# A change to a kernel

A Trainium2 kernel in raw Bass. Each change is traced through the code before it is run; then its result is given, and at the end why.

## The inputs

From the reference program:

~~~python
D_MODEL = 1024
BATCH = 1
SEQ = 256
DEPTH = 2
N_HEADS_MLA = 8
MLA_QK_NOPE = 64
MLA_QK_ROPE = 32
MLA_V = 64
MLA_Q_RANK = 768
MLA_KV_RANK = 256
MLA_QK = MLA_QK_NOPE + MLA_QK_ROPE
N_HEADS_SB = 8
SB_HEAD = 64
N_HEADS_MOBA = 8
MOBA_HEAD = 64
MOBA_BLOCK = 256
MOBA_TOPK = 3
MOBA_Q_CHUNK = 32
Q_BLOCK = 128
ROPE_THETA = 500000.0
PARTIAL_ROPE_DIM = MOBA_HEAD // 4
D_FF = 4 * D_MODEL
N_BRANCH = 3
EPS = 1e-6
NEG_INF = -1e30
W_MLA = N_HEADS_MLA * MLA_V
W_SB = N_HEADS_SB * SB_HEAD
W_MOBA = N_HEADS_MOBA * MOBA_HEAD
IN_SPLITS = (MLA_Q_RANK, MLA_KV_RANK, MLA_QK_ROPE, 3 * W_SB, 3 * W_MOBA, N_BRANCH * D_MODEL)
D_IN = sum(IN_SPLITS)
SPLIT_POINTS = [int(v) for v in np.cumsum(IN_SPLITS)[:-1]]
GRID_W = 64
CTX_LEN = 256
D_MIX = D_MODEL
W_F = D_MIX // 4
W_ATT = D_MIX // 4
W_CONV = D_MIX // 4
W_POOL = D_MIX // 4
HEAD_DIM = 64
N_HEADS = W_ATT // HEAD_DIM
N_KV_HEADS = N_HEADS // 2
GQA = N_HEADS // N_KV_HEADS
KV_DIM = N_KV_HEADS * HEAD_DIM
F_HEADS = 4
def setup_inputs(seed=0):
    out = dict(first_inputs(seed))
    for name, value in second_inputs(seed + 1).items():
        if name != "x":
            out[name + "_2"] = value
    return out
def setup_inputs(seed=0):
    import zlib
    import numpy as np
    out = dict(_drawn_inputs(seed))
    spreads = {}
    factors = {'norm1_g': 4.847,
     'q_norm_g': 8.0,
     'kv_norm_g': 8.0,
     'final_norm_g': 2.745,
     'ctx_2': 6.793,
     'b_mod_2': 2.819,
     'q_gain_2': 28.794,
     'k_gain_2': 29.594,
     'conv_b_2': 43.37,
     'pool_scale_2': 4.818}
    for name, (base, spread) in spreads.items():
        noise = np.random.default_rng([zlib.crc32(name.encode()), seed]).standard_normal(out[name].shape)
        drawn = base * np.exp(spread * noise) if base else spread * noise
        out[name] = __import__('jax').numpy.asarray(drawn.astype(out[name].dtype))
    for name, factor in factors.items():
        out[name] = (out[name] * factor).astype(out[name].dtype)
    return out
~~~

## The kernel

This version passes the check below. Parts that the changes do not touch are left out, as marked.

~~~python
from contextlib import ExitStack
from functools import partial
import numpy as np
import concourse.bass as bass
from concourse import mybir
F32 = mybir.dt.float32
F32R = mybir.dt.float32r
BF16 = mybir.dt.bfloat16
I32 = mybir.dt.int32
ACT = mybir.ActivationFunctionType
ALU = mybir.AluOpType
AX_X = mybir.AxisListType.X
# ... lines 13 to 18 left out
DEPTH = 2
HD = 64
# ... lines 21 to 25 left out
RAW = 5
CHUNK_RING = 3
SPLIT = 2
SLOT = KT * CW
# ... lines 30 to 39 left out
GB, WSB, GC, WMB, GA, WMLA, WOUT, FF = 22, 26, 28, 32, 34, 38, 40, 44
FF_ORDER = [("up", 0), ("up", 1), ("down", 0), ("up", 2), ("down", 1), ("up", 3), ("down", 2), ("down", 3)]
FF_STEPS = [(kind, q, c) for kind, q in FF_ORDER for c in range(4)]
N_CHUNKS = FF + len(FF_STEPS)
PAIR_STEP = [6, 8, 10, 12, 17, 19, 21, 23, 25, 27, 29, 31]
PAIR_LAG = 2
# ... lines 46 to 77 stand in the diff
SPREAD_STEP = 16
R_ADA, R_N1, R_N2, R_QN, R_KVN, R_MOD2 = 0, 48, 56, 64, 70, 72
N_ROWS = R_MOD2 + N_MOD2
GROUP_COLS = 16
def is_down(j):
    return j >= FF and FF_STEPS[j - FF][0] == "down"
# ... lines 84 to 91 left out
RING = [sum(units_of(i % N_CHUNKS) for i in range(g)) for g in range(DEPTH * N_CHUNKS + 1)]
DONE = [sum(max(1, units_of(i % N_CHUNKS)) for i in range(g)) for g in range(DEPTH * N_CHUNKS + 1)]
UP_NO = {FF + i: 4 * q + c for i, (kind, q, c) in enumerate(FF_STEPS) if kind == "up"}
DOWN_END = {q: FF + i + 1 for i, (kind, q, c) in enumerate(FF_STEPS) if kind == "down" and c == 3}
NORM1, NORM_Q, NORM_KV, NORM2 = range(4)
K_IDENT, K_ONES, K_TRI, K_BLK, K_PAST, K_NEG = (i * P for i in range(6))
# ... lines 98 to 129 left out
class Links:
    def __init__(self, engine, sem):
        self.engine, self.sem, self.n = engine, sem, 0
    def __call__(self, instruction):
        self.n += 1
        instruction.then_inc(self.sem, 1)
        self.engine.wait_ge(self.sem, self.n)
def row_products(pe, out, c, tiles, first, last):
    for j, (t, moving) in enumerate(tiles):
        product = pe.matmul(out[32 * j:32 * j + 32, :], c[:, t, :], moving, start=first, stop=last,
                            skip_group_check=True)
    return product
# ... lines 142 to 146 left out
class Memory:
# ... lines 148 to 153 left out
    def sem(self, name):
        s = self.stack.enter_context(self.nc.semaphore(f"{self.tag}_{name}"))
        self.sems.append(s)
        return s
# ... lines 158 to 167 left out
def first_layers(nc, a, keep):
    with ExitStack() as stack:
        m = Memory(nc, stack, "first")
        raw = [m.sb(f"raw{i}", [P, SLOT]) for i in range(RAW)]
# ... lines 172 to 212 left out
        start_ada = [raw[3][:], raw[4][:], raw[5], gate.rearrange("p k t -> p (k t)"), area[:, 12 * S:20 * S], raw[2][:],
                     raw[1][:], raw[3][:]]
        c_rows = area[0:3 * KT, 0:P]
        rows = [area[0:N_ROWS, (1 + l) * P:(2 + l) * P] for l in range(DEPTH)]
# ... lines 217 to 232 left out
        cols_ps = t_bank[0][:, 256:256 + DEPTH * N_ROWS]
        acc = [s_bank[0], s_bank[1], t_bank[0], o_bank]
        rows_ps = misc
        group_ps = misc[:, 0:GROUP_COLS]
        ssq = {n: (t_bank[1] if n in (NORM1, NORM2) else misc)[:, 0:S] for n in (NORM1, NORM_Q, NORM_KV, NORM2)}
        const_in, c_in, pos_in, rows_in = (m.sem(n) for n in ("const_in", "c_in", "pos_in", "rows_in"))
        x_in = m.sem("x_in")
        start_in = [m.sem(f"start_in{i}") for i in range(len(START_UNITS))]
        raw_in = [m.sem(f"raw_in{i}") for i in range(RAW + 1)]
        evacuated = [m.sem(f"evacuated{i}") for i in range(2)]
        x_turned, c_turned, c_expd, c_cleared, c_ready, cols_turned, cols_ready = (
            m.sem(n) for n in ("x_turned", "c_turned", "c_expd", "c_cleared", "c_ready", "cols_turned", "cols_ready"))
        pos_ready, pos_spread, ang_ready, sin_ready, table_ready = (
# ... lines 246 to 253 stand in the diff
        ident, ones = k[:, K_IDENT:K_IDENT + P], k[:, K_ONES:K_ONES + P]
        tri, past = k[:, K_TRI:K_TRI + P], k[:, K_PAST:K_PAST + P]
        eps_col = k[:, K_COL + COL_EPS:K_COL + COL_EPS + 1]
        one_col = k[:, K_ONES:K_ONES + 1]
        def diagonal(t):
# ... lines 259 to 279 stand in the diff
                return KT, QK
            if UQ <= j < UKV:
                return Q_RANK // P, 2 * QK
            if j == UKV:
                return KV_RANK // P, 1024
# ... lines 285 to 287 left out
        def source_of(j):
# ... lines 289 to 305 left out
            if j < FF:
                return "w_out", 0, (j - WOUT) * CW
            kind, q, c = FF_STEPS[j - FF]
            return ("w_ff1", 0, q * D + c * CW) if kind == "up" else ("w_ff2", q * D, c * CW)
# ... lines 310 to 312 left out
        def half_columns(g, half):
            nk, nc_ = shape_of(g % N_CHUNKS)
            n = nk // 2 * nc_
            return slice(half * n, half * n + n)
        def split_ahead(split, g, half):
            if g + SPLIT < DEPTH * N_CHUNKS:
                early = half_columns(g + SPLIT, 0).stop <= half_columns(g, 0).stop and units_of(g % N_CHUNKS) <= 2
# ... lines 320 to 322 left out
                    split(g + SPLIT, half)
        def landed(engine, item):
            buffer, n = place[item]
            engine.wait_ge(raw_in[buffer], 16 * (n + 1))
        def norms_before(j):
# ... lines 328 to 333 stand in the diff
            engine.wait_ge(evacuated[u % 2], u // 2 + 1)
        def pair_stage(j):
            return [(n, s) for s in (2, 1, 0) for n, at in enumerate(PAIR_STEP) if at + s * PAIR_LAG == j]
        def qkv(branch):
            return {SB: (sb_q, sb_k, sb_v), MB: (mb_q, mb_k, mb_v), MLA: (mla_q, mla_k, mla_v)}[branch]
# ... lines 339 to 344 left out
        rope_no = {j: n for n, j in enumerate(sorted(ropes))}
        def table(kind, which, lo, hi, n):
            t = {("mla", 0): keep.cos_mla, ("mla", 1): keep.sin_mla, ("mb", 0): keep.cos_mb,
                 ("mb", 1): keep.sin_mb}[kind, which]
            return t[lo:hi, :].rearrange("p (a t) -> p a t", a=1).broadcast_to([hi - lo, n, S])
        def split_high(act, g, half):
            landed(act, ("chunk", g))
# ... lines 352 to 356 left out
            c = half_columns(g, half)
            act.activation(w_hi[g % SPLIT][:, c], raw[g % CHUNK_RING][:, c], ACT.Copy).then_inc(hi_made, 1)
        def split_low(dve, g, half):
            dve.wait_ge(hi_made, 2 * g + half + 1)
            c = half_columns(g, half)
# ... lines 362 to 368 stand in the diff
        def group_columns(pe, n):
            pe.wait_ge(rows_copied, n + 1)
            sel = K_SEL + 4 if GROUPS[n][1] == "mod2" else K_SEL
            select_columns(pe, group_ps, row_sums, k[:, sel:sel + 4]).then_inc(columns_done, 1)
        def keep_group(dve, n):
            l, kind, g = GROUPS[n]
            dve.wait_ge(columns_done, n + 1)
            if kind == "mod2":
                picked = group_ps.rearrange("p (b h v) -> p h b v", b=4, h=2)
                kept = keep.mod2[:, l, 8 * g:8 * g + 8, :].rearrange("p (h b) v -> p h b v", h=2)
                bias = all_cols[:, l, R_MOD2 + 8 * g:R_MOD2 + 8 * g + 8].rearrange("p (h b) -> p h b", h=2)
                for v in range(2):
                    last = dve.tensor_tensor(kept[:, :, :, v], picked[:, :, :, v], bias, ALU.add)
            else:
                at = GROUP_COLS * g
# ... lines 384 to 389 stand in the diff
            link(dve.scalar_tensor_tensor(out=var[:], in0=var[:], scalar=-0.5, in1=rstd[:], op0=ALU.mult, op1=ALU.mult))
            link(dve.tensor_tensor(var[:], var[:], rstd[:], ALU.mult))
            link(dve.scalar_tensor_tensor(out=rstd[:], in0=var[:], scalar=1.5, in1=rstd[:], op0=ALU.add, op1=ALU.mult))
        def layer(l, next_x_ready):
            base = l * N_CHUNKS
            cols, mod = all_cols[:, l, :], all_mod[:, l, :]
            sq_ready, ssq_done, rstd_guess, ssq_used, full_ready, h_hi_made, h_ready = (
                m.sem(f"{n}{l}") for n in ("sq_ready", "ssq_done", "rstd_guess", "ssq_used", "full_ready", "h_hi_made", "h_ready"))
            lat_scaled, lat_hi_made, lat_ready = (m.sem(f"{n}{l}") for n in ("lat_scaled", "lat_hi_made", "lat_ready"))
            rope_swapped, rope_cos, rope_done, kpe_spread = (
                m.sem(f"{n}{l}") for n in ("rope_swapped", "rope_cos", "rope_done", "kpe_spread"))
            scores_done, second_done = (m.sem(f"{n}{l}") for n in ("scores_done", "second_done"))
            z_ready, max_ready, exp_ready, prob_ready = (
                m.sem(f"{n}{l}") for n in ("z_ready", "max_ready", "exp_ready", "prob_ready"))
            arg_ready, arg_exp, prob_t_ready, o_hi_made, o_ready = (
                m.sem(f"{n}{l}") for n in ("arg_ready", "arg_exp", "prob_t_ready", "o_hi_made", "o_ready"))
            gate_ready, merge_added, merged_hi, merged_ready = (
                m.sem(f"{n}{l}") for n in ("gate_ready", "merge_added", "merged_hi", "merged_ready"))
            ff_hi_made, ff_ready, x_ready = (m.sem(f"{n}{l}") for n in ("ff_hi_made", "ff_ready", "x_ready"))
            def tensor(pe):
                def products(j, outs, nk, first=None, frees=True, start=True, stop=True):
                    for t in range(nk):
                        if 2 * t in (0, nk):
                            pe.wait_ge(lo_made, 2 * (base + j) + 1 + (t > 0))
                        if first is not None:
                            pe.wait_ge(*first(t))
                        for n, (out, still, moving) in enumerate(outs):
                            pe.matmul(out, still[0](t), moving[0](t), start=start and t == n == 0, stop=False,
                                      skip_group_check=True)
                            pe.matmul(out, still[0](t), moving[1](t), start=False, stop=False,
                                      skip_group_check=True)
                            last = pe.matmul(out, still[1](t), moving[0](t), start=False,
                                             stop=stop and t == nk - 1, skip_group_check=True)
# ... lines 423 to 443 stand in the diff
                            pe.wait_ge(sq_ready, 4 * (norm == NORM2) + t // 2 + 1)
                        last = pe.matmul(ssq[norm], ones, sq[:, t, :], start=t == 0, stop=t == KT - 1)
                    last.then_inc(ssq_done, 1)
                def latent_squares(norm):
                    lo, hi = (0, 6) if norm == NORM_Q else (6, 8)
                    for t in range(lo, hi, 2):
                        wait_evacuated(pe, RING[base + QL + t // 2])
                    pe.wait_ge(ssq_used, norm)
                    pe.wait_ge(group_kept, groups_before(base + LAT_STEP[norm - NORM_Q]))
                    for t in range(lo, hi):
                        last = pe.matmul(ssq[norm], ones, sq[:, t, :], start=t == lo, stop=t == hi - 1)
                    last.then_inc(ssq_done, 1)
                def scores(n):
                    branch, pair = n // 4, n % 4
                    q, kk, _ = qkv(branch)
                    if pair == 0:
                        for j in {SB: range(QL), MB: range(MBV, UQ), MLA: ()}[branch]:
                            wait_evacuated(pe, RING[base + j])
                        if branch == MB:
                            pe.wait_ge(rope_done, rope_no[MBV - 1] + 1)
                        if branch == MLA:
                            for e in range(6):
                                wait_evacuated(pe, RING[base + UKV] + e)
# ... lines 467 to 532 left out
                def chunk(j):
# ... lines 534 to 559 left out
                    elif is_out(j):
# ... lines 561 to 565 left out
                    elif is_down(j):
                        _, q, c = FF_STEPS[j - FF]
# ... lines 568 to 570 left out
                    else:
                        first = None
                        if j in (0, FF):
                            first = lambda t: (h_ready, 8 * (j == FF) + t + 1)
# ... lines 575 to 579 left out
                for j in range(N_CHUNKS):
                    if j == FF:
                        sum_squares(NORM2)
                    for n, stage in pair_stage(j):
                        (scores, second_products, values)[stage](n)
                    if j == LAT_STEP[0]:
                        latent_squares(NORM_Q)
                    if j == LAT_STEP[1]:
# ... lines 588 to 597 stand in the diff
                    for t in range(0, KT, 2):
                        if norm == NORM2:
                            wait_evacuated(act, RING[base + WOUT + t // 2])
                        else:
                            act.wait_ge(x_ready, t // 2 + 1)
# ... lines 603 to 647 left out
                def evacuate(j):
                    if is_out(j) or WOUT <= j < FF or is_down(j):
                        return
                    for e in range(units_of(j)):
                        u = RING[base + j] + e
                        act.wait_ge(unit_done, DONE[base + j] + e + 1)
                        done, bank = evacuated[u % 2], dense[u % 2]
                        two = bank[:].rearrange("p (m t) -> p m t", m=2)
                        if j < SBV:
                            dst = (sb_q if j < SBK else sb_k)[:, 2 * (j % 2):2 * (j % 2) + 2, :]
                            act.activation(dst, two, ACT.Copy,
                                           scale=HEAD_SCALE if j < SBK else 1.0).then_inc(done, 1)
                        elif j in (SBV, SBV + 1, MBV, MBV + 1):
                            v, c = (sb_v, j - SBV) if j < QL else (mb_v, j - MBV)
                            act.activation(v[:, :, c * CW:(c + 1) * CW], two, ACT.Copy).then_inc(done, 1)
                        elif j == KPE:
                            act.activation(kpe[64:96, :], bank[64:96, 0:S], ACT.Copy).then_inc(done, 1)
                        elif j < KPE:
                            t = 2 * (j - QL)
                            act.activation(lat[:, t:t + 2, :], two, ACT.Copy)
                            act.activation(sq[:, t:t + 2, :], two, ACT.Square).then_inc(done, 1)
                        elif j < MBV:
                            act.activation(ropes[j][0], two, ACT.Copy,
                                           scale=HEAD_SCALE if j < MBK else 1.0).then_inc(done, 1)
                        elif j < UKV:
                            act.activation(mla_q[0:QK, 2 * (j - UQ):2 * (j - UQ) + 2, :], two[0:QK], ACT.Copy,
                                           scale=MLA_SCALE).then_inc(done, 1)
                        elif j == UKV and e < 4:
                            act.activation(mla_k[0:HD, 2 * e:2 * e + 2, :], two[0:HD], ACT.Copy).then_inc(done, 1)
                        elif j == UKV:
                            if e == 4:
                                act.wait_ge(kpe_spread, 1)
                            act.activation(mla_v[:, e - 4, :], bank[:], ACT.Copy).then_inc(done, 1)
                        elif j < WOUT:
                            t = 2 * ((j - GB) % 6)
                            if t == 0 and j > GB:
                                wait_evacuated(act, RING[base + j] - 1)
                            g = gate[:, t:t + 2, :]
                            act.activation(g, two, ACT.Exp, scale=-1.0).then_inc(done, 1)
# ... lines 687 to 689 left out
                        else:
                            n, (_, q, c) = UP_NO[j], FF_STEPS[j - FF]
                            act.activation(relu[n % 2], two, ACT.Relu).then_inc(done, 1)
# ... lines 693 to 696 left out
                            if c == 0 and q >= 2:
                                act.wait_ge(unit_done, DONE[base + DOWN_END[q - 2]])
# ... lines 699 to 727 left out
            def gpsimd(pool):
                for j in range(N_CHUNKS):
                    if j in ropes:
                        t, lo, hi, kind, _ = ropes[j]
                        n = t.shape[1]
                        pool.wait_ge(rope_swapped, rope_no[j] + 1)
                        pool.tensor_tensor(t, t, table(kind, 0, lo, hi, n), ALU.mult).then_inc(rope_cos, 1)
# ... lines 735 to 741 left out
                    if WMB <= j < GA or WMLA <= j < WOUT:
                        for e in range(2):
                            t = 4 * (j % 2) + 2 * e
                            wait_evacuated(pool, RING[base + j] + e)
                            pool.tensor_tensor(merged[:, t:t + 2, :], merged[:, t:t + 2, :], gated[:, t:t + 2, :],
                                               ALU.add).then_inc(merge_added, 1)
            def vector(dve, link):
# ... lines 749 to 753 left out
                def norm_x(n, norm):
                    if l or n:
                        rstd_end(norm, D)
                    dve.wait_ge(group_kept, GROUPS.index((l, "ada", 2 * n)) + 1)
# ... lines 758 to 787 left out
                def rope(j):
                    t, lo, hi, kind, swap = ropes[j]
                    n, no = t.shape[1], rope_no[j]
                    wait_evacuated(dve, RING[base + j])
# ... lines 792 to 796 left out
                    dve.tensor_tensor(t, t, other, ALU.add).then_inc(rope_done, 1)
# ... lines 798 to 834 left out
                def evacuate(j):
                    if j in ropes:
                        rope(j)
                    elif is_out(j):
                        first = {WSB: 0, WMB: 1, WMLA: 2}[j - j % 2]
                        dve.wait_ge(gate_ready, 4 * first + 4)
                        for e in range(2):
                            t, u = 4 * (j % 2) + 2 * e, RING[base + j] + e
                            dve.wait_ge(unit_done, DONE[base + j] + e + 1)
# ... lines 844 to 849 left out
                    elif WOUT <= j < FF:
                        u = RING[base + j]
                        dve.wait_ge(unit_done, DONE[base + j] + 1)
# ... lines 853 to 859 left out
                    elif is_down(j) and FF_STEPS[j - FF][1] == 3:
                        c = FF_STEPS[j - FF][2]
                        dve.wait_ge(unit_done, DONE[base + j + 1])
                        last = residual(2 * c, acc[c], 40)
                        if l + 1 < DEPTH:
                            last.then_inc(next_x_ready, 1)
                def residual(t, bank, gate_at):
                    for c in range(2):
                        last = dve.scalar_tensor_tensor(
                            out=keep.x[:, t + c, :], in0=bank[:, c * S:(c + 1) * S],
                            scalar=mod[:, gate_at + t + c:gate_at + t + c + 1], in1=keep.x[:, t + c, :],
                            op0=ALU.mult, op1=ALU.add)
# ... lines 872 to 876 left out
                for j in range(N_CHUNKS):
                    if j == FF:
# ... lines 879 to 881 left out
                    for n in groups_at(base + j, SELECT_LAG):
                        keep_group(dve, n)
                    if j == WOUT:
                        dve.wait_ge(group_kept, GROUPS.index((l, "ada", 1)) + 1)
                    split_ahead(partial(split_low, dve), base + j, 0)
                    evacuate(j)
                    split_ahead(partial(split_low, dve), base + j, 1)
                    for i, at in enumerate(LAT_STEP):
                        if at <= j <= at + 2:
                            (latent_root, latent_scale, latent_low)[j - at](NORM_Q + i)
                    if WMLA <= j < WOUT:
                        for e in range(2):
                            t = 4 * (j - WMLA) + 2 * e
                            dve.wait_ge(merged_hi, 2 * (j - WMLA) + e + 1)
# ... lines 896 to 901 stand in the diff
        first = layer(0, later[-1]["x_ready"])
        layers = [first, later]
        sq_ready, ssq_done, rstd_guess, ssq_used, x_ready = (
            first[-1][n] for n in ("sq_ready", "ssq_done", "rstd_guess", "ssq_used", "x_ready"))
        def const_col(c):
            return k[:, K_COL + c:K_COL + c + 1]
        with nc.Block() as block:
            @block.sync
            def _(sp):
                def load_start(i):
                    if i == 7:
                        sp.wait_ge(unit_summed, 1)
                    sp.dma_start(start_ada[i], a["w_ada"][0, i * P:(i + 1) * P, 0:SLOT]).then_inc(start_in[i], 16)
                def load(item):
# ... lines 916 to 923 stand in the diff
                        l, j = divmod(item[1], N_CHUNKS)
                        name, r0, c0 = source_of(j)
                        nk, ncol = shape_of(j)
                        src, dst = a[name][l, r0:r0 + nk * P, c0:c0 + ncol], view(raw[buffer], j)
                    else:
                        l, kind, i = item
                        if kind == "mod2" and buffer == RAW:
                            sp.wait_ge(values_done[l], 4 * MB + 4)
                        if kind == "mod2":
# ... lines 933 to 935 left out
                        dst = raw[buffer][:].rearrange("p (k c) -> p k c", k=2 if kind == "mod2" else 1)
                    sp.dma_start(dst, src.rearrange("(k p) c -> p k c", p=P)).then_inc(raw_in[buffer], 16)
                sp.dma_start(pos_i, a["positions"]).then_inc(pos_in, 16)
                for v, src in enumerate((a["c"][0], a["c_2"][0], a["c_ctx_2"])):
                    sp.dma_start(c_rows[v * KT:(v + 1) * KT, :], src.rearrange("(k p) -> k p", p=P)).then_inc(c_in, 16)
                sp.dma_start(k[:], a["consts1"]).then_inc(const_in, 16)
                for i in range(4):
                    load_start(i)
                sp.dma_start(x_tok, a["x"].rearrange("b (t p) d -> p (b t) d", p=P)).then_inc(x_in, 16)
                for l in range(DEPTH):
                    for name, at, n in (("b_ada", R_ADA, 48), ("norm1_g", R_N1, 8), ("norm2_g", R_N2, 8),
                                        ("q_norm_g", R_QN, 6), ("kv_norm_g", R_KVN, 2), ("b_mod_2", R_MOD2, N_MOD2)):
                        sp.dma_start(rows[l][at:at + n, :], a[name][l].rearrange("(k p) -> k p", p=P)).then_inc(
# ... lines 949 to 951 left out
                load(("chunk", 0))
                load_start(6)
                load_start(7)
                for item in stream[1:]:
                    load(item)
            @block.tensor
            def _(pe):
# ... lines 959 to 964 left out
                def start_unit(i):
                    pe.wait_ge(start_in[i], 16)
                    row_products(pe, rows_ps[:], keep.c_ada, [(i, start_ada[i][:, 512 * j:512 * j + 512]) for j in range(4)],
                                 i == 0, i == 7).then_inc(unit_summed, 1)
                pe.wait_ge(c_ready, 1)
# ... lines 970 to 979 left out
                pe.wait_ge(rows_in, 16 * 6 * DEPTH)
# ... lines 981 to 995 left out
            def _(act):
# ... lines 997 to 1013 left out
                act.activation(all_cols[:], cols_ps.rearrange("p (l r) -> p l r", l=DEPTH), ACT.Copy).then_inc(
# ... lines 1015 to 1027 left out
            def _(dve):
# ... lines 1029 to 1036 left out
                dve.tensor_tensor(keep.c_mod[:, :, 0:2], c_col[:, KT:3 * KT].rearrange("p (v k) -> p k v", v=2),
                                  c_ps[:, KT:3 * KT].rearrange("p (v k) -> p k v", v=2), ALU.mult).then_inc(c_ready, 1)
# ... lines 1039 to 1062 left out
            def _(pool):
                pool.memset(keep.c_ada[:], 0.0)
                pool.memset(keep.c_mod[:], 0.0).then_inc(c_cleared, 1)
# ... lines 1066 to 1075 left out
GRID_W = 64
# ... lines 1077 to 1080 left out
def constants_second():
# ... lines 1082 to 1085 left out
    at = np.where((i[:, None] % HD) < 32, n[None, :] // GRID_W, n[None, :] % GRID_W).astype(np.float32)
# ... lines 1087 to 1106 left out
def second_start(nc, a, keep, keep2):
    with ExitStack() as stack:
# ... lines 1109 to 1115 left out
        rows_in, ctx_in, const_in, turned, copied, cols_turned, cols_ready = (
            m.sem(n) for n in ("rows_in", "ctx_in", "const_in", "turned", "copied", "cols_turned", "cols_ready"))
        sq_ready, ssq_done, rstd_guess, act_link, dve_link = (
            m.sem(n) for n in ("sq_ready", "ssq_done", "rstd_guess", "act_link", "dve_link"))
# ... lines 1120 to 1122 left out
        with nc.Block() as block:
            @block.sync
            def _(sp):
                sp.dma_start(ctx_tok[:], a["ctx_2"].rearrange("b (t p) d -> p (b t) d", p=P)).then_inc(ctx_in, 16)
                for l in range(DEPTH):
                    at = l * N_ROWS2
# ... lines 1129 to 1137 left out
                sp.dma_start(rows[n_rows - KT:n_rows, :], a["final_norm_g"].rearrange("(k p) -> k p", p=P)).then_inc(
                    rows_in, 16)
                sp.dma_start(keep2.consts[:], a["consts2"]).then_inc(const_in, 16)
                sp.wait_ge(const_in, 16)
            @block.tensor
            def _(pe):
# ... lines 1144 to 1155 left out
                pe.wait_ge(rows_in, 16 * (8 * DEPTH + 1))
# ... lines 1157 to 1189 left out
def second_layer(nc, a, keep, keep2, l):
# ... lines 1191 to 1193 left out
    PARTS = SEQ2
    NH = 2 // PARTS
    with ExitStack() as stack:
        m = Memory(nc, stack, f"second{l}")
        raw = [m.sb(f"raw{i}", [P, KT, W2]) for i in range(RAW2)]
# ... lines 1199 to 1202 left out
        O_TILE = {0: 0, 1: 1, 6: 2, 7: 3, 2: 0, 3: 1, 4: 2, 5: 3}
# ... lines 1204 to 1237 left out
        small_in = m.sem("small_in")
        raw_in = [m.sem(f"raw_in{i}") for i in range(RAW2)]
        evacuated = [m.sem(f"evacuated{i}") for i in range(2)]
        hi_made, half_used, unit_done, blank, amp_ready, context_ready, pool_link = (
            m.sem(n) for n in ("hi_made", "half_used", "unit_done", "blank", "amp_ready", "context_ready", "pool_link"))
        lo_made = [m.sem(f"lo_made{i}") for i in range(2)]
        sq_ready, ssq_done, rstd_guess, ssq_used, full_ready, h_hi_made, h_ready = (
            m.sem(n) for n in ("sq_ready", "ssq_done", "rstd_guess", "ssq_used", "full_ready", "h_hi_made", "h_ready"))
        qk_scaled, qk_cos, qk_ready, k_moved = (m.sem(n) for n in ("qk_scaled", "qk_cos", "qk_ready", "k_moved"))
        qk_swapped = m.sem("qk_swapped")
        scores_done, second_done, values_done, max_ready, exp_ready, prob_ready, prob_t_ready, o_read = (
            m.sem(n) for n in ("scores_done", "second_done", "values_done", "max_ready", "exp_ready", "prob_ready",
                               "prob_t_ready", "o_read"))
        silu_soft, silu_log, silu_exp, result_ready, o_hi_made, o_ready = (
            m.sem(n) for n in ("silu_soft", "silu_log", "silu_exp", "result_ready", "o_hi_made", "o_ready"))
        act_link, dve_link = m.sem("act_link"), m.sem("dve_link")
        k = keep.consts
        k2 = keep2.consts
        ident, ones, blk = (k[:, c:c + P] for c in (K_IDENT, K_ONES, K_BLK))
# ... lines 1257 to 1262 left out
        units = parts("q") + (kv + parts("za") if ctx_out else parts("za") + kv)
# ... lines 1264 to 1310 left out
        def landed(engine, c):
            engine.wait_ge(raw_in[c % RAW2], 16 * (c // RAW2 + 1))
# ... lines 1313 to 1331 left out
        def result_part(key):
# ... lines 1333 to 1339 left out
            at = O_TILE[first + e * NH]
            return silu[gate][:, halves(e), 0:T], lambda part: (
                (own_hi, own_lo) if name == "zc" else (h_hi, h_lo))[part][:, at:at + NH, 0:T]
        with nc.Block() as block:
            @block.sync
            def _(sp):
                for c, i in enumerate(chunks):
                    if c >= RAW2:
                        for half in range(2):
                            wait_low(sp, c - RAW2, half)
# ... lines 1350 to 1353 left out
                    sp.dma_start(raw[c % RAW2][:], src.rearrange("(k p) c -> p k c", p=P)).then_inc(
                        raw_in[c % RAW2], 16)
                    if c == RAW2:
                        sp.dma_start(wf[:], a["w_fourier_2"][l].rearrange("(k p) c -> p k c", p=P)).then_inc(
                            small_in, 16)
                        sp.wait_ge(blank, 1)
# ... lines 1360 to 1364 left out
            def _(pe):
# ... lines 1366 to 1421 left out
                def unit(n):
# ... lines 1423 to 1440 left out
                    elif n in chunk_no:
# ... lines 1442 to 1444 left out
                        if name == "out":
                            if e == 0:
                                pe.wait_ge(o_ready, len(result_no))
                            at = e % PARTS
                        else:
                            at = e
# ... lines 1451 to 1478 left out
                    elif name == "fourier_seq":
                        for t in range(T // P):
                            wait_evacuated(pe, unit_no["fourier_head", t])
                        for i in range(NH):
                            for s in range(SEQ2):
                                for tt in range(TT):
                                    for part in range(2):
                                        at = K2_FN + (2 * tt + part) * S
# ... lines 1487 to 1512 left out
            def _(act):
                link = Links(act, act_link)
                def split(c, half):
# ... lines 1516 to 1522 left out
                    act.activation(w_hi[c % SPLIT][:, r, :], raw[c % RAW2][:, r, :], ACT.Copy).then_inc(hi_made, 1)
# ... lines 1524 to 1538 left out
                def high(key):
                    n = result_no[key]
                    part, place = result_part(key)
                    act.wait_ge(result_ready, n + 1)
                    act.activation(place(0), part, ACT.Copy).then_inc(o_hi_made, 1)
                def evacuate(n):
                    name, e = units[n]
                    bank, done = dense[n % 2], evacuated[n % 2]
# ... lines 1547 to 1647 left out
            def _(dve):
# ... lines 1649 to 1689 left out
                def head_norm(i):
                    lo, hi, w, _, unit = groups[i]
# ... lines 1692 to 1715 left out
                def low(key):
                    n = result_no[key]
                    part, place = result_part(key)
# ... lines 1719 to 1730 left out
                def evacuate(n):
                    name, e = units[n]
                    bank, done = dense[n % 2], evacuated[n % 2]
# ... lines 1734 to 1819 left out
        self.mod2 = m.sb("mod2", [P, DEPTH, N_MOD2, 2])
# ... lines 1821 to 1851 left out
        keep = Keep(Memory(nc, stack, "keep"))
# ... lines 1853 to 1856 left out
            keep.c_ada, keep.c_mod = (m.sb(n, [P, KT, 32]) for n in ("c_ada", "c_mod"))
# ... lines 1858 to 1885 left out
~~~

## The check

Each version is built for the chip and then run in the instruction-level simulator with its race detector on. The run must end, and the outputs must be finite and agree with the reference within bounds. A version can fail by a data race, a semaphore race, a deadlock, NaN or inf, wrong values, a read of memory that it has not written, or a refusal by the build. The simulator fills memory that was never written with NaN and refuses most reads of bytes that still belong to an earlier tile.

## Change 1, to the kernel above

~~~diff
--- before.py
+++ after.py
@@ -46,32 +46,33 @@
 SB, MB, MLA = range(3)
 N_MOD2 = 24
 START_UNITS = [(0, "ada", n) for n in range(8)]
-FF_BATCHES = ((0, 3), (4, 1), (8, 2), (12, 2), (16, 2), (20, 2))
-ADA_BATCHES = (((2, 3), (6, 3), (10, 2), (18, 2), (21, 2), (24, 2), (27, 2), (30, 2), (33, 2), (36, 2), (39, 2)),
-               ((0, 3), (5, 3), (9, 2), (18, 2), (22, 2), (26, 2), (30, 2)))
-ADA_UNITS = ([(0, "ada", n) for n in range(8, 24)] + [(1, "ada", n) for n in range(8)],
-             [(1, "ada", n) for n in range(8, 24)])
-THIRD_UNTIL = 9
-def batches():
-    out, slots = [], [0, 1, 2]
-    for l in range(DEPTH):
-        left = ADA_UNITS[l] + [(l, "mod2", n) for n in range(12)]
-        for step, n in [*ADA_BATCHES[l], *((FF + at, n) for at, n in FF_BATCHES)]:
-            took = [i for i in slots if i < 2 or step <= THIRD_UNTIL or step >= FF][:n]
-            slots = [i for i in slots if i not in took] + took
-            out.append((l * N_CHUNKS + step, left[:n], took))
-            left = left[n:]
-    return out
-BATCHES = batches()
-UNIT_STEP = {u: g for g, units, _ in BATCHES for u in units}
-UNIT_SLOT = {u: i for _, units, slots in BATCHES for u, i in zip(units, slots)}
-UNITS = START_UNITS + list(UNIT_STEP)
+L1 = N_CHUNKS
+TURNS = ([(FF, (0, "mod2", n), n) for n in range(3)] + [(FF + 4 + 3 * n, (0, "mod2", 3 + n), 2) for n in range(6)] +
+         [(L1, (0, "mod2", 9 + n), (2 + n) % 3) for n in range(3)] + [(L1 + FF, (1, "mod2", n), n) for n in range(3)] +
+         [(L1 + FF + 4 + 4 * ((n + 1) // 2), (1, "mod2", 3 + n), n % 3) for n in range(9)])
+FOLDS = ([(2 + 2 * n, (0, "ada", 8 + n), n % 2) for n in range(16)] +
+         [(FF + 2 + 2 * n, (1, "ada", n), n % 2) for n in range(8)] +
+         [(L1 + 4 + 2 * n, (1, "ada", 8 + n), n % 2) for n in range(16)])
+SUM_LAG = 2
 def group_of(unit):
     l, kind, n = unit
     return l, kind, n // (4 if kind == "mod2" else 8)
-GROUPS = list(dict.fromkeys(group_of(u) for u in UNITS))
-GROUP_UNITS = {g: [u for u in UNITS if group_of(u) == g] for g in GROUPS}
-GROUP_END = {g: UNIT_STEP.get(GROUP_UNITS[g][-1], -2) for g in GROUPS}
+FOLDED = [unit for _, unit, _ in FOLDS]
+FOLD_STEP = {unit: g for g, unit, _ in FOLDS}
+FOLD_GROUPS = list(dict.fromkeys(group_of(u) for u in FOLDED))
+FOLD_MEMBERS = {g: [u for u in FOLDED if group_of(u) == g] for g in FOLD_GROUPS}
+SUMS = sorted([(g, u) for g, u, _ in TURNS] + [(FOLD_STEP[m[-1]] + SUM_LAG, g) for g, m in FOLD_MEMBERS.items()],
+              key=lambda item: item[0])
+SUM_STEP = {item: g for g, item in SUMS}
+SUM_NO = {item: n for n, item in enumerate(START_UNITS + [("sum", *item) if item in FOLD_MEMBERS else item for _, item in SUMS])}
+UNIT_SLOT = {unit: slot for _, unit, slot in TURNS + FOLDS}
+USES = sorted([(g, u) for g, u, _ in TURNS] + [(g, u) for g, u, _ in FOLDS], key=lambda item: item[0])
+GROUPS = [(0, "ada", 0)] + list(dict.fromkeys(item if item in FOLD_MEMBERS else group_of(item) for _, item in SUMS))
+TURN_MEMBERS = {g: [u for _, u, _ in TURNS if group_of(u) == g] for g in GROUPS if g[1] == "mod2"}
+GROUP_LAST = {g: ("sum", *g) if g in FOLD_MEMBERS else TURN_MEMBERS[g][-1] for g in GROUPS[1:]}
+GROUP_LAST[GROUPS[0]] = START_UNITS[-1]
+GROUP_END = {g: SUM_STEP[g] if g in FOLD_MEMBERS else SUM_STEP[TURN_MEMBERS[g][-1]] for g in GROUPS[1:]}
+GROUP_END[GROUPS[0]] = -2
 SELECT_LAG = 1
 LOAD_LAG = 5
 LAT_STEP = (12, 15)
@@ -246,8 +247,8 @@
             m.sem(n) for n in ("pos_ready", "pos_spread", "ang_ready", "sin_ready", "table_ready"))
         neg_ready = m.sem("neg_ready")
         hi_made, lo_made, half_used, unit_done = (m.sem(n) for n in ("hi_made", "lo_made", "half_used", "unit_done"))
-        unit_summed, rows_copied, columns_done, group_kept = (
-            m.sem(n) for n in ("unit_summed", "rows_copied", "columns_done", "group_kept"))
+        unit_folded, unit_summed, rows_copied, columns_done, group_kept = (
+            m.sem(n) for n in ("unit_folded", "unit_summed", "rows_copied", "columns_done", "group_kept"))
         act_link, dve_link = m.sem("act_link"), m.sem("dve_link")
         values_done = [m.sem(f"values_done{l}") for l in range(DEPTH)]
         k = keep.consts
@@ -259,21 +260,28 @@
             return t.rearrange("p (b t) -> p b t", b=3)[:, 0:3:2, :]
         past2 = past.rearrange("p (a t) -> p a t", a=1).broadcast_to([P, 2, P])
         place, before, came = {}, {}, [[] for _ in raw]
-        for item in [("chunk", g) for g in range(DEPTH * N_CHUNKS)] + UNITS[len(START_UNITS):]:
+        for item in [("chunk", g) for g in range(DEPTH * N_CHUNKS)] + [unit for _, unit in USES]:
             buffer = item[1] % CHUNK_RING if item[0] == "chunk" else CHUNK_RING + UNIT_SLOT[item]
             place[item] = buffer, len(came[buffer])
             before[item] = came[buffer][-1] if came[buffer] else None
             came[buffer].append(item)
+        def heir(unit):
+            members = FOLD_MEMBERS[group_of(unit)]
+            return None if unit == members[-1] else members[members.index(unit) + 1]
+        def free_step(unit):
+            if unit not in FOLD_STEP:
+                return SUM_STEP[unit]
+            return FOLD_STEP[heir(unit)] if heir(unit) else SUM_STEP[group_of(unit)]
         def load_step(unit):
             if before[unit] is None:
                 return 3
-            free = UNIT_STEP[before[unit]]
+            free = free_step(before[unit])
             if place[unit][0] == RAW and unit[1] == "mod2":
                 free = max(free, unit[0] * N_CHUNKS + WMLA)
             return free + LOAD_LAG
         stream = []
         for g in range(DEPTH * N_CHUNKS):
-            stream += [unit for unit in UNITS[len(START_UNITS):] if load_step(unit) == g]
+            stream += [unit for _, unit in USES if load_step(unit) == g]
             stream.append(("chunk", g))
         def shape_of(j):
             if j == KPE:
@@ -328,6 +336,8 @@
             return 1 + sum(j > at for at in LAT_STEP) if j > LAT_STEP[0] else 0
         def groups_before(at):
             return sum(GROUP_END[g] + SELECT_LAG < at for g in GROUPS)
+        def step_of(group):
+            return SUM_STEP[group] if group in FOLD_MEMBERS else SUM_STEP[TURN_MEMBERS[group][0]]
         def groups_at(at, lag):
             return [n for n, g in enumerate(GROUPS) if GROUP_END[g] + lag == at]
         def wait_evacuated(engine, u):
@@ -362,7 +372,7 @@
             dve.tensor_tensor(w_lo[g % SPLIT][:, c], raw[g % CHUNK_RING][:, c], w_hi[g % SPLIT][:, c].bitcast(F32),
                               ALU.subtract).then_inc(lo_made, 1)
         def copy_rows(act, n):
-            act.wait_ge(unit_summed, UNITS.index(GROUP_UNITS[GROUPS[n]][-1]) + 1)
+            act.wait_ge(unit_summed, SUM_NO[GROUP_LAST[GROUPS[n]]] + 1)
             if n:
                 act.wait_ge(columns_done, n)
             act.activation(row_sums[:], rows_ps[:], ACT.Copy).then_inc(rows_copied, 1)
@@ -384,6 +394,18 @@
                 last = dve.tensor_tensor(in_columns(all_mod[:, l, at:at + GROUP_COLS]), in_blocks(group_ps),
                                          in_columns(all_cols[:, l, R_ADA + at:R_ADA + at + GROUP_COLS]), ALU.add)
             last.then_inc(group_kept, 1)
+        def fold(dve, unit):
+            landed(dve, unit)
+            w, factor = raw[place[unit][0]], keep.c_ada[:, unit[2] % 8, 0:1]
+            if unit == FOLD_MEMBERS[group_of(unit)][0]:
+                dve.wait_ge(c_ready, 1)
+                done = dve.tensor_scalar(w[:], w[:], factor, None, ALU.mult)
+            else:
+                older = FOLDED[FOLDED.index(unit) - 1]
+                dve.wait_ge(unit_folded, FOLDED.index(unit))
+                done = dve.scalar_tensor_tensor(out=w[:], in0=w[:], scalar=factor, in1=raw[place[older][0]][:],
+                                                op0=ALU.mult, op1=ALU.add)
+            done.then_inc(unit_folded, 1)
         def newton(dve, link, norm, dim, used):
             dve.tensor_scalar(var[:], ssq[norm], 1.0 / dim, EPS, ALU.mult, ALU.add).then_inc(*used)
             dve.wait_ge(used[0], norm + 1)
@@ -423,21 +445,28 @@
                         if frees and 2 * t + 2 == nk:
                             last.then_inc(half_used, 1)
                     return last
+                def free_rows(group):
+                    pe.wait_ge(group_kept, GROUPS.index(group))
+                    if norms_before(step_of(group) - base):
+                        pe.wait_ge(ssq_used, norms_before(step_of(group) - base))
                 def row_unit(unit):
-                    _, kind, i = unit
-                    members = GROUP_UNITS[group_of(unit)]
+                    _, _, i = unit
+                    members = TURN_MEMBERS[group_of(unit)]
                     landed(pe, unit)
                     if unit == members[0]:
-                        pe.wait_ge(group_kept, GROUPS.index(group_of(unit)))
-                        if norms_before(UNIT_STEP[unit] - base):
-                            pe.wait_ge(ssq_used, norms_before(UNIT_STEP[unit] - base))
+                        free_rows(group_of(unit))
                     w = raw[place[unit][0]]
-                    if kind == "mod2":
-                        tiles = [(2 * (i % 4) + j // 2, w[:, 512 * j:512 * j + 512]) for j in range(4)]
-                    else:
-                        tiles = [(i % 8, w[:, 512 * j:512 * j + 512]) for j in range(4)]
-                    row_products(pe, rows_ps[:], keep.c_mod if kind == "mod2" else keep.c_ada, tiles,
-                                 unit == members[0], unit == members[-1]).then_inc(unit_summed, 1)
+                    tiles = [(2 * (i % 4) + j // 2, w[:, 512 * j:512 * j + 512]) for j in range(4)]
+                    row_products(pe, rows_ps[:], keep.c_mod, tiles, unit == members[0], unit == members[-1]).then_inc(
+                        unit_summed, 1)
+                def group_sum(group):
+                    unit = FOLD_MEMBERS[group][-1]
+                    pe.wait_ge(unit_folded, FOLDED.index(unit) + 1)
+                    free_rows(group)
+                    w = raw[place[unit][0]]
+                    tiles = [(0, w[:, 512 * j:512 * j + 512]) for j in range(4)]
+                    row_products(pe, rows_ps[:], ones[:, 0:32].rearrange("p (a c) -> p a c", a=1), tiles, True,
+                                 True).then_inc(unit_summed, 1)
                 def sum_squares(norm):
                     for t in range(KT):
                         if t % 2 == 0:
@@ -588,10 +617,9 @@
                         latent_squares(NORM_KV)
                     for n in groups_at(base + j, SELECT_LAG):
                         group_columns(pe, n)
-                    for at, units, _ in BATCHES:
+                    for at, item in SUMS:
                         if at == base + j:
-                            for unit in units:
-                                row_unit(unit)
+                            (group_sum if item in FOLD_MEMBERS else row_unit)(item)
                     chunk(j)
             def scalar(act, link):
                 def squares(norm):
@@ -896,6 +924,9 @@
                             dve.tensor_tensor(h_lo[:, t:t + 2, :], merged[:, t:t + 2, :],
                                               h_hi[:, t:t + 2, :].bitcast(F32), ALU.subtract).then_inc(
                                                   merged_ready, 1)
+                    for at, unit, _ in FOLDS:
+                        if at == base + j:
+                            fold(dve, unit)
             return tensor, scalar, gpsimd, vector, dict(sq_ready=sq_ready, ssq_done=ssq_done, rstd_guess=rstd_guess,
                                                         ssq_used=ssq_used, x_ready=x_ready)
         later = layer(1, None)
@@ -916,8 +947,12 @@
                     buffer, n = place[item]
                     if n and item[0] == "chunk":
                         sp.wait_ge(lo_made, 2 * before[item][1] + 2)
+                    elif n and before[item] in FOLD_STEP and heir(before[item]):
+                        sp.wait_ge(unit_folded, FOLDED.index(heir(before[item])) + 1)
+                    elif n and before[item] in FOLD_STEP:
+                        sp.wait_ge(unit_summed, SUM_NO["sum", *group_of(before[item])] + 1)
                     elif n:
-                        sp.wait_ge(unit_summed, UNITS.index(before[item]) + 1)
+                        sp.wait_ge(unit_summed, SUM_NO[before[item]] + 1)
                     elif item != ("chunk", 0):
                         sp.wait_ge(unit_summed, len(START_UNITS))
                     if item[0] == "chunk":
~~~

### Trace

1. Hunks in order.
   - Module tables: batches become `TURNS` (mod2 units through PE), `FOLDS` (ada units through DVE) and `SUMS`, with `USES`, `GROUPS`, `GROUP_END` and `UNIT_SLOT`.
   - Semaphores: `unit_folded` is added.
   - Placement: `place`, `before`, `heir`, `free_step`, `load_step` and `stream`, over raw buffers 3, 4 and 5.
   - `step_of` is added.
   - `copy_rows`: its count comes from `SUM_NO`.
   - `fold`: two DVE operations in place on raw.
   - PE: `free_rows`, mod2-only `row_unit`, and `group_sum` with a ones stationary into `rows_ps` (misc).
   - PE loop: runs over `SUMS`.
   - DVE loop: folds at the end of each step.
   - SP `load`: new waits on `unit_folded` and `unit_summed`.

2. The tables by hand. `FF` = 44 and there are 32 FF steps, so `N_CHUNKS` = 76 and `L1` = 76.
   - Layer 0 folds: steps 2, 4, ..., 32, units ada 8 to 23, slots alternating 0 and 1.
   - Folds of (1, ada, 0..7): 46 to 60. Folds of (1, ada, 8..23): 80 to 110.
   - Fold sums: 18, 34, 62, 96, 112.
   - Layer 0 turns: 44 (units 0, 1, 2 in slots 0, 1, 2), then 48, 51, 54, 57, 60, 63 in slot 2, then three at 76.
   - Layer 1 turns: 120 three times, 124, then pairs at 128, 132, 136, 140.
   - `GROUPS`: (0,ada,0), (0,ada,1), (0,ada,2), (0,mod2,0), (0,mod2,1), (1,ada,0), (0,mod2,2), (1,ada,1), (1,ada,2), (1,mod2,0..2). Their ends are -2, 18, 34, 48, 60, 62, 76, 96, 112, 124, 132, 140. The ends ascend, so a counting semaphore `group_kept` agrees with the indices.

3. Can groups overlap in `rows_ps`? Group (0,mod2,1) ends at 60, its columns are selected at 61, and the sum of (1,ada,0) follows at 62. That group's columns come at 63, where the loop calls `group_columns` before the `SUMS` loop. Then (0,mod2,8) begins under `pe.wait_ge(group_kept, GROUPS.index(group))`, which is 6, meaning groups 0 to 5 are kept. DVE reaches `keep_group` at the start of its step 63, needing PE only through step 62 and these columns. That closes.

   Group (0,mod2,2) stays open from 63 to 76. The latent norms that share misc run at steps 12 and 15 of each layer (88 and 91 in layer 1), outside that interval. `latent_squares` at 88 waits for `groups_before(88)` = 7, and `group_kept` reaches 7 at step 77. That closes too.

4. Are the results ready for their readers? `norm_x` in layer 0 for NORM2 needs (0,ada,2), kept at 35, before 44. `WOUT` = 40 needs (0,ada,1), kept at 19. Layer 1 needs (1,ada,0), kept at 63; (1,ada,1), kept at 97, before 116; and (1,ada,2), kept at 113, before 120. All are in time.

5. The fold arithmetic. Unit 8 is scaled by `keep.c_ada[:, 0, 0:1]`; unit 9 does `w*factor + raw[older]`, and so on to unit 15. `dve.wait_ge(unit_folded, FOLDED.index(unit))` orders each fold but a group's first after the previous one's write, on the same DVE; the Trainium skill's VectorE page says the DRAIN after every DVE op does not make such a read safe, and this wait supplies the semaphore. Folding sums over k-tiles within each partition, and the ones stationary then sums over partitions, which is the old product regrouped. The column that `c_ada` fills and the dtype of raw are set in lines left out.

6. Reuse of buffers 3 and 4. Unit 10 replaces unit 8 in buffer 3. `heir` of unit 8 is unit 9, so SP waits `unit_folded` >= 2, given by the fold at step 4. Its load step is 4 + 5 = 9, against a fold of unit 10 at step 6. DVE at step 6 therefore waits in `landed` for a load placed before chunk 9 in the stream. Does SP get past chunks 6 to 8? Those loads wait for `lo_made` of chunks 3 to 5.

   `split_ahead` makes low parts two chunks ahead, so DVE has split chunk 8 by the end of its step 6, before the fold call in that step. Chunk 8's load needs `lo_made` of chunk 5, made at step 3. The load therefore gets through, and the stall resolves.

7. Buffer 5, slot 2. Who uses it first? Folds use only slots 0 and 1, and chunks use only buffers 0 to 2. In `USES`, the first slot-2 entry is (0, mod2, 2) at step 44, so `before[(0, "mod2", 2)]` is `None`. `load_step` then takes `if before[unit] is None: return 3` and never reaches `free = max(free, unit[0] * N_CHUNKS + WMLA)`. In the removed tables, ada units were allowed slot 2 up to `THIRD_UNTIL = 9`, so a mod2 unit there had a predecessor and got that bound.

   The unit therefore enters `stream` at g = 3, ahead of chunk 3, along with ada units 8 and 9, whose buffers are also first used.

8. Does an early load merely finish early? In `load`, n is 0 and the item is not chunk 0, so SP first waits `unit_summed` >= 8, which the start units meet. Then comes `if kind == "mod2" and buffer == RAW: sp.wait_ge(values_done[l], 4 * MB + 4)`. Here `buffer` = `CHUNK_RING` + 2 = 5 = `RAW`, and `MB` = 1, so SP waits for `values_done[0]` >= 8.

   The increment stands in lines left out, but the semaphore is named for the `values` stage. `pair_stage` puts that stage for pair 0 at 6 + 4 = step 10, and for pair 7 at 23 + 4 = step 27. Even `scores(0)` at step 6 waits `wait_evacuated` for every chunk in `range(QL)`, so it cannot run on chunks 0 to 2.

9. Can anything else load chunk 3? The printed loads all sit in the one SP program: `for item in stream[1:]: load(item)`. A wait on a sequencer holds what follows it in that stream. Chunk 3 stands directly behind the blocked item, so its `raw_in` never rises; ACT stops in `landed(act, ("chunk", g))` for g = 3, `hi_made` and `lo_made` stop, and PE stops at chunk 3. `values_done` cannot reach 8. The cycle is SP -> values -> PE -> chunk 3 -> SP, on every schedule.

10. Remaining place: `copy_rows` uses `SUM_NO[GROUP_LAST[...]] + 1`. For group 0 that is 8; for (0,ada,1) it is 9, the first sum after the eight start units. The counts agree.

11. Weighing. The folds, sums and group counts hold as far as printed. The certain fault is the hoisted first load of buffer 5, whose guard waits for attention work that depends on loads queued behind it. It comes before any output and does not depend on timing. The forecast is a deadlock early in layer 0, with SP waiting on `values_done0`.

Verdict before the run: it deadlocks (chance of passing: 3 in 100).

### Result

The version deadlocked.

~~~text
DeadlockException: Deadlock detected!
simulate(): machine quiescent with 10 timeline(s) still parked — deadlock:
  Core 0: ACT waits for SP, SP waits for PE, PE waits for ACT.
  Core 0: ACT is stuck at I-9367 (EventSemaphore, just before kernel.py:368): first_raw_in0 (Sem113) is 16 and must be >= 32. SP I-92 (DMACopy, kernel.py:972) would add 16, but comes 1 instruction after I-90, where SP is stuck; 49 more instructions would add to it.
  Core 0: SP is stuck at I-90 (DMACopy, kernel.py:972): first_values_done0 (Sem145) is 0 and must be >= 8. PE I-1152 (Matmult, kernel.py:547) would add 1, but comes 363 instructions after I-767, where PE is stuck; 11 more instructions would add to it.
  Core 0: PE is stuck at I-767 (EventSemaphore, just before kernel.py:439): first_evacuated1 (Sem120) is 0 and must be >= 1. ACT I-9370 (Activation, kernel.py:686) would add 1, but comes 2 instructions after I-9367, where ACT is stuck; 70 more instructions would add to it.
  Core 0: DVE is stuck at I-11323 (TensorTensor, kernel.py:372): first_hi_made (Sem134) is 6 and must be >= 7. ACT I-9368 (Activation, kernel.py:368) would add 1, but comes 1 instruction after I-9367,
~~~

## Trying a fix

Steps 7 to 9 found it. SP at I-90 reads `first_values_done0` 0 and needs 8; ACT's `first_raw_in0`, 16 of 32, is chunk 3 queued behind it; PE needs ACT. The early `return 3` must not skip the `WMLA` bound for a first user of buffer `RAW`.

~~~diff
--- before.py
+++ after.py
@@ -274,7 +274,5 @@
             return FOLD_STEP[heir(unit)] if heir(unit) else SUM_STEP[group_of(unit)]
         def load_step(unit):
-            if before[unit] is None:
-                return 3
-            free = free_step(before[unit])
+            free = free_step(before[unit]) if before[unit] else 3 - LOAD_LAG
             if place[unit][0] == RAW and unit[1] == "mod2":
                 free = max(free, unit[0] * N_CHUNKS + WMLA)
~~~

Only (0, mod2, 2) moves: its load goes to 38 + 5 = 43, ahead of its use at 44, and `values_done0` reaches 8 around step 27. Units ada 8 and 9 still load at 3. The other loads close by count, such as the load at 49 for use at 48. What stays open is hidden: the column that `c_ada` fills, what the `K_SEL` columns select, and the left-out reuse of buffer 5's bytes. Chance of passing: 82 in 100.

The patched version passed the check.

The run confirms the bound and bears out the forecast for the simulator; the patched version was not run on a chip. The patch cures the fault. It gives up only the early place of (0, mod2, 2) in `stream`, which its guard made impossible anyway. Both other first users, ada 8 and 9, keep g = 3, and no second place needs mending. The one run does not test the hunks for folds, sums and loads separately.

## Why change 1 failed

A guarded load in a single in-order program must stand behind every load that its guard's work needs. The rule comes from the code: the SP program issues the loads in order. Before the change an ada unit was buffer 5's first user, so each mod2 unit there passed through the `max` in `load_step`. The patched line has no early exit, so a first user passes through it too. The same waits would hang a chip.

The trace in hindsight. The forecast of a deadlock was right. Steps 7 to 9 decided it: early stream place, wait for 8, chunk 3 behind it.

Step 9's "PE stops at chunk 3" fits the message, though the step names no wait for it. PE is parked on `first_evacuated1`, needing 1. By `wait_evacuated` that is unit 1, whose bank `dense[1]` goes next to unit 3, which is chunk 3 if the first chunks have one unit each (`units_of` is left out).

Step 8 took the source of `values_done` from its name, the increment being left out; the message settles that PE gives it. The patched version's pass settles the doubts left open on the folds, sums and group counts for the simulator.

To carry over. When a change moves units between ring buffers, recompute which item is first in each buffer and check that an early return for "no predecessor" does not skip another lower bound on its place in a single in-order load stream whose guard waits on work needing later loads.
